# Two hybrid layers: windowed attention, gated matrix-memory recurrence, squared-ReLU feed-forward

A Trainium2 kernel in Tile, and a series of changes to it. Each change is traced through the code, then its result is given.

The kernel keeps the residual stream transposed in eight `xT` tiles (in token order in `xtok` for the last feed-forward part) and streams every weight chunk through `wraw` and `wsp`, splitting it into a high and a low F32R part so that `mm3` forms each product from three matmuls. Each layer runs windowed attention over four blocks of 128 positions, then a recurrence with one decay matrix per head, then gated branch projections, the output projection and a feed-forward part in four slices. TensorE accumulates in six "mm" and two "aux" PSUM banks, ScalarE and VectorE evacuate them, and GpSimd takes masks and some products. Wide intermediates share 2 KiB slots under tag "a" (40, for operands with long lives) and tag "t" (16, for short ones). Each slot passes to the next tile of its tag, in first-write order, once every access to the earlier tile has finished, and the generated semaphores enforce that.

## The inputs

The reference program's inputs, by name, type and shape:

~~~text
x: float32 [1, 512, 1024]
norm_mix: float32 [2, 1024]
w_in: float32 [2, 1024, 4360]
att_q_norm: float32 [2, 64]
att_k_norm: float32 [2, 64]
att_sinks: float32 [2, 8]
m_gate_bias: float32 [2, 8]
m_head_norm: float32 [2, 512]
w_att_branch: float32 [2, 512, 1024]
w_m_branch: float32 [2, 512, 1024]
w_out: float32 [2, 1024, 1024]
norm_ffn: float32 [2, 1024]
w_ff1: float32 [2, 1024, 4096]
w_ff2: float32 [2, 4096, 1024]
~~~

## The kernel

This version passes the check below.

~~~python
from contextlib import ExitStack
import concourse.bass as bass
import concourse.tile as tile
from concourse import mybir
from concourse._compat import with_exitstack
from concourse.masks import make_identity
F32 = mybir.dt.float32
F32R = mybir.dt.float32r
I32 = mybir.dt.int32
AF = mybir.ActivationFunctionType
ALU = mybir.AluOpType
AX = mybir.AxisListType
P = 128
T = 512
NB = T // P
D = 1024
KT = D // P
DFF = 4096
DEPTH = 2
EPS = 1e-6
HQ, HKV, HD = 8, 2, 64
MH, MQK, MV = 4, 64, 128
ROPE = 16
C_Q, C_K, C_V, C_QM, C_VM, C_OM, C_IF, C_G = 0, 512, 640, 768, 1280, 1792, 2304, 2312
NEG = -1.0e30
@with_exitstack
def hybrid_kernel(ctx, tc, x, norm_mix, w_in, att_q_norm, att_k_norm, att_sinks, m_gate_bias,
                  m_head_norm, w_att_branch, w_m_branch, w_out, norm_ffn, w_ff1, w_ff2,
                  rope_cos, rope_sin, out):
    nc = tc.nc
    ve, sc, gp, pe = nc.vector, nc.scalar, nc.gpsimd, nc.tensor
    const = ctx.enter_context(tc.tile_pool(name="const", bufs=1))
    wraw = ctx.enter_context(tc.tile_pool(name="wraw", bufs=4))
    wsp = ctx.enter_context(tc.tile_pool(name="wsp", bufs=4))
    act = ctx.enter_context(tc.tile_pool(name="act", bufs=40))
    tmp = ctx.enter_context(tc.tile_pool(name="tmp", bufs=16))
    sgp = ctx.enter_context(tc.tile_pool(name="sgp", bufs=2))
    mid = ctx.enter_context(tc.tile_pool(name="mid", bufs=1))
    small = ctx.enter_context(tc.tile_pool(name="small", bufs=3))
    psum = ctx.enter_context(tc.tile_pool(name="psum", bufs=6, space=bass.MemoryType.PSUM))
    paux = ctx.enter_context(tc.tile_pool(name="paux", bufs=2, space=bass.MemoryType.PSUM))
    uid = [0]
    def nm(s):
        uid[0] += 1
        return f"{s}_{uid[0]}"
    def slot(dt=F32, shape=(P, T)):
        return act.tile(list(shape), dt, tag="a", name=nm("a"))
    def quad():
        return sgp.tile([P, 4, T], F32, tag="sg", name=nm("sg"))
    def temp(dt=F32):
        return tmp.tile([P, T], dt, tag="t", name=nm("t"))
    def bank(shape=(P, T)):
        return psum.tile(list(shape), F32, tag="mm", name=nm("mm"))
    def aux(shape=(P, T)):
        return paux.tile(list(shape), F32, tag="aux", name=nm("aux"))
    def sm(shape, tag, bufs=None):
        return small.tile(list(shape), F32, tag=tag, name=nm(tag), bufs=bufs)
    def f32(ap):
        return ap.bitcast(F32)
    ident = const.tile([P, P], F32, name="ident")
    make_identity(nc, ident)
    ones = const.tile([P, P], F32, name="ones")
    gp.memset(ones, 1.0)
    tri_u = const.tile([P, P], F32, name="tri_u")
    tri_l = const.tile([P, P], F32, name="tri_l")
    gp.affine_select(out=tri_u, in_=ones, compare_op=ALU.is_ge, fill=0.0, base=0,
                     pattern=[[1, P]], channel_multiplier=-1)
    gp.affine_select(out=tri_l, in_=ones, compare_op=ALU.is_ge, fill=0.0, base=0,
                     pattern=[[-1, P]], channel_multiplier=1)
    neg = const.tile([MH, P], F32, name="neg")
    gp.memset(neg, NEG)
    sel = const.tile([MH, MH, P], F32, name="sel")
    gp.affine_select(out=sel, in_=ones[:MH, 0:1].unsqueeze(2).to_broadcast([MH, MH, P]),
                     compare_op=ALU.is_equal, fill=0.0, base=0,
                     pattern=[[-1, MH], [0, P]], channel_multiplier=1)
    grow = const.tile([40, P], F32, name="grow")
    for l in range(DEPTH):
        nc.gpsimd.dma_start(grow[8 * l:8 * l + 8, :], norm_mix[l].rearrange("(k p) -> k p", p=P))
        nc.gpsimd.dma_start(grow[16 + 8 * l:24 + 8 * l, :], norm_ffn[l].rearrange("(k p) -> k p", p=P))
        nc.gpsimd.dma_start(grow[32 + 4 * l:36 + 4 * l, :], m_head_norm[l].rearrange("(k p) -> k p", p=P))
    gps = aux([P, 40])
    pe.transpose(gps, grow, ident[:40, :40])
    gcol = const.tile([P, 40], F32, name="gcol")
    ve.tensor_copy(gcol, gps)
    def g_mix(l, k):
        return gcol[:, 8 * l + k:8 * l + k + 1]
    def g_ffn(l, k):
        return gcol[:, 16 + 8 * l + k:17 + 8 * l + k]
    def g_head(l, k):
        return gcol[:, 32 + 4 * l + k:33 + 4 * l + k]
    cosx = const.tile([P, NB, ROPE], F32, name="cosx")
    sinx = const.tile([P, NB, ROPE], F32, name="sinx")
    nc.gpsimd.dma_start(cosx, rope_cos.rearrange("(b p) r -> p b r", p=P))
    nc.gpsimd.dma_start(sinx, rope_sin.rearrange("(b p) r -> p b r", p=P))
    gq = const.tile([P, DEPTH, HD], F32, name="gq")
    gk = const.tile([P, DEPTH, HD], F32, name="gk")
    sinks = const.tile([P, DEPTH, HQ], F32, name="sinks")
    gbias = const.tile([P, DEPTH, 2 * MH], F32, name="gbias")
    for dst, src in ((gq, att_q_norm), (gk, att_k_norm), (sinks, att_sinks), (gbias, m_gate_bias)):
        nc.gpsimd.dma_start(dst, src.partition_broadcast(P))
    gqs = const.tile([P, DEPTH, HD], F32, name="gqs")
    ve.tensor_scalar(gqs, gq, HD ** -0.5, None, op0=ALU.mult)
    def chunk(src, width=T):
        with tc.high_priority():
            raw = wraw.tile([P, T], F32, tag="w", name=nm("w"))
            off = 0
            for s in src:
                n = s.shape[1]
                nc.sync.dma_start(raw[:, off:off + n], s)
                off += n
            wh = wsp.tile([P, T], F32R, tag="wh", name=nm("wh"))
            wl = wsp.tile([P, T], F32R, tag="wl", name=nm("wl"))
            sc.activation(wh[:, :off], raw[:, :off], AF.Copy)
            ve.tensor_tensor(wl[:, :off], raw[:, :off], f32(wh[:, :off]), op=ALU.subtract)
        return wh, wl
    def split(src, scale=None, get=lambda: slot(F32R)):
        h, lo = get(), get()
        if scale is None:
            sc.activation(h, src, AF.Copy)
            ve.tensor_tensor(lo, src, f32(h), op=ALU.subtract)
        else:
            sc.activation(h, src, AF.Copy, scale=scale)
            ve.scalar_tensor_tensor(lo, src, scale, f32(h), op0=ALU.mult, op1=ALU.subtract)
        return h, lo
    def mm3(ps, sh, sl, mh, ml, first, last):
        pe.matmul(ps, sh, mh, start=first, stop=False)
        pe.matmul(ps, sh, ml, start=False, stop=False)
        pe.matmul(ps, sl, mh, start=False, stop=last)
    def feat_group(acts, srcs, evac):
        n = len(acts)
        ps = [bank() for _ in range(4)]
        for k in range(n):
            wh, wl = chunk(srcs(k))
            ah, al = acts[k]
            for m in range(4):
                c = slice(m * P, (m + 1) * P)
                mm3(ps[m], wh[:, c], wl[:, c], ah, al, k == 0, k == n - 1)
        with tc.high_priority():
            for m in range(4):
                evac(m, ps[m])
    def tok_group(acts, srcs, evac, width=T):
        n = len(acts)
        ps = [bank() for _ in range(4)]
        for k in range(n):
            wh, wl = chunk(srcs(k))
            ah, al = acts[k]
            for b in range(NB):
                c = slice(b * P, (b + 1) * P)
                mm3(ps[b][:, :width], ah[:, c], al[:, c], wh[:, :width], wl[:, :width],
                    k == 0, k == n - 1)
        with tc.high_priority():
            for b in range(NB):
                evac(b, ps[b][:, :width])
    def rsqrt(dst, v, tag):
        shape = list(v.shape)
        t = sm(shape, tag + "t")
        sc.activation(t, v, AF.Ln)
        sc.activation(dst, t, AF.Exp, scale=-0.5)
        t2 = sm(shape, tag + "u")
        ve.tensor_tensor(t2, dst, dst, op=ALU.mult)
        ve.tensor_tensor(t2, t2, v, op=ALU.mult)
        ve.tensor_scalar(t2, t2, -0.5, 1.5, op0=ALU.mult, op1=ALU.add)
        ve.tensor_tensor(dst, dst, t2, op=ALU.mult)
    class Norm:
        def __init__(self, gain):
            self.gain, self.acts, self.acc = gain, [], None
        def add(self, k, xt):
            self.acts.append(split(xt, self.gain(k)))
            sq = temp()
            sc.activation(sq, xt, AF.Square)
            if self.acc is None:
                self.acc = sq
            else:
                ve.tensor_tensor(self.acc, self.acc, sq, op=ALU.add)
        def finish(self):
            ps = aux([P, NB])
            for b in range(NB):
                pe.matmul(ps[:, b:b + 1], self.acc[:, b * P:(b + 1) * P], ones[:, 0:1],
                          start=True, stop=True)
            v = sm([P, NB], "nv")
            ve.tensor_scalar(v, ps, 1.0 / D, EPS, op0=ALU.mult, op1=ALU.add)
            col = sm([P, NB], "ncol")
            rsqrt(col, v, "nr")
            dg = temp()
            for b in range(NB):
                ve.tensor_scalar(dg[:, b * P:(b + 1) * P], ident, col[:, b:b + 1], None, op0=ALU.mult)
            pb = aux()
            pe.matmul(pb, ones, dg, start=True, stop=True)
            row = temp()
            sc.activation(row, pb, AF.Copy)
            return col, row
    xT = [const.tile([P, T], F32, name=f"xT{k}") for k in range(KT)]
    norm = Norm(lambda k: g_mix(0, k))
    for k2 in range(KT // 2):
        xin = [temp() for _ in range(2)]
        for i in range(2):
            k = 2 * k2 + i
            nc.scalar.dma_start(xin[i].rearrange("p (b c) -> p b c", b=NB),
                                x[0, :, k * P:(k + 1) * P].rearrange("(b p) c -> p b c", p=P))
        for i in range(2):
            k = 2 * k2 + i
            ps = aux()
            for b in range(NB):
                pe.transpose(ps[:, b * P:(b + 1) * P], xin[i][:, b * P:(b + 1) * P], ident)
            ve.tensor_copy(xT[k], ps)
            norm.add(k, xT[k])
    for l in range(DEPTH):
        W = w_in[l]
        def wcols(c0, n):
            return lambda k: [W[k * P:(k + 1) * P, c0:c0 + n]]
        acts = norm.acts
        col_row = [None]
        def inv():
            if col_row[0] is None:
                col_row[0] = norm.finish()
            return col_row[0]
        q_tok = [temp() for _ in range(NB)]
        kvi = mid.tile([P, NB, 264], F32, tag="kvi", name=nm("kvi"))
        def ev_q(b, ps):
            sc.activation(q_tok[b], ps, AF.Copy, scale=inv()[0][:, b:b + 1])
        def ev_kv(b, ps):
            sc.activation(kvi[:, b, :], ps, AF.Copy, scale=inv()[0][:, b:b + 1])
        tok_group(acts, wcols(C_Q, 512), ev_q)
        tok_group(acts, lambda k: [W[k * P:(k + 1) * P, C_K:C_K + 256],
                                   W[k * P:(k + 1) * P, C_IF:C_IF + 8]], ev_kv, width=264)
        col, row = inv()
        ig = sm([P, NB, MH], "ig", 1)
        fg = sm([P, NB, MH], "fg", 1)
        ve.tensor_tensor(ig, kvi[:, :, 256:260],
                         gbias[:, l:l + 1, 0:MH].to_broadcast([P, NB, MH]), op=ALU.add)
        ve.tensor_tensor(fg, kvi[:, :, 260:264],
                         gbias[:, l:l + 1, MH:].to_broadcast([P, NB, MH]), op=ALU.add)
        fa = sm([P, NB, MH], "fa", 1)
        ve.scalar_tensor_tensor(fa, fg, -1.0, fg, op0=ALU.mult, op1=ALU.min)
        sc.activation(fa, fa, AF.Exp)
        fw = sm([P, NB, MH], "fw", 1)
        ve.tensor_scalar(fw, fa, 1.0, None, op0=ALU.add)
        fr = sm([P, NB, MH], "fr", 1)
        ve.tensor_scalar(fr, fw, -1.0, None, op0=ALU.add)
        ve.tensor_tensor(fr, fa, fr, op=ALU.subtract)
        fl = sm([P, NB, MH], "fl", 1)
        sc.activation(fl, fw, AF.Ln)
        ve.tensor_tensor(fl, fl, fr, op=ALU.add)
        lf = sm([P, NB, MH], "lf", 1)
        ve.scalar_tensor_tensor(lf, fg, 0.0, fl, op0=ALU.min, op1=ALU.subtract)
        bps = aux([P, 3 * NB * MH])
        pe.matmul(bps[:, 0:16], tri_u, lf.rearrange("p b h -> p (b h)"), start=True, stop=True)
        pe.matmul(bps[:, 16:32], ones, lf.rearrange("p b h -> p (b h)"), start=True, stop=True)
        for b in range(NB):
            pe.matmul(bps[:MH, 32 + b:33 + b], lf[:, b, :], ones[:, 0:1], start=True, stop=True)
        bl = sm([P, 2, NB, MH], "bl", 1)
        ve.tensor_copy(bl.rearrange("p a b h -> p (a b h)"), bps[:, 0:32])
        gr = sm([MH, NB], "gr", 1)
        ve.tensor_copy(gr, bps[:MH, 32:36])
        acol = sm([P, NB, MH], "acol", 1)
        ve.tensor_tensor(acol, ig, bl[:, 0], op=ALU.subtract)
        bias = sm([P, NB, NB, MH], "bias", 1)
        for s in range(NB):
            ve.tensor_copy(bias[:, s, s, :], acol[:, s, :])
            for t in range(s + 1, NB):
                ve.tensor_tensor(bias[:, s, t, :], bias[:, s, t - 1, :], bl[:, 1, t - 1, :], op=ALU.add)
        aps = aux([MH, T])
        for b in range(NB):
            pe.transpose(aps[:, b * P:(b + 1) * P], acol[:, b, :], ident)
        cm = mid.tile([MH, T], F32, tag="cm", name=nm("cm"))
        mp = sm([MH, NB], "mp", 1)
        ve.memset(mp, 0.0)
        for b in range(NB):
            s_ = slice(b * P, (b + 1) * P)
            ve.tensor_tensor_scan(cm[:, s_], aps[:, s_], neg, mp[:, b:b + 1],
                                  op0=ALU.max, op1=ALU.max)
            if b + 1 < NB:
                ve.tensor_tensor(mp[:, b + 1:b + 2], cm[:, (b + 1) * P - 1:(b + 1) * P],
                                 gr[:, b:b + 1], op=ALU.add)
        cps = aux([P, NB * MH])
        for b in range(NB):
            pe.transpose(cps[:, b * MH:(b + 1) * MH], cm[:, b * P:(b + 1) * P], ident[:MH, :MH])
        em = sm([P, NB, MH], "em", 1)
        ve.tensor_tensor(em.rearrange("p b h -> p (b h)"), cps,
                         bl[:, 0].rearrange("p b h -> p (b h)"), op=ALU.add)
        sc.activation(em, em, AF.Exp, scale=-1.0)
        ssq = sm([P, NB, 10], "ssq", 1)
        for b in range(NB):
            sq = temp()
            gp.tensor_tensor(sq, q_tok[b], q_tok[b], op=ALU.mult)
            ve.tensor_reduce(ssq[:, b, 0:8], sq.rearrange("p (h d) -> p h d", d=HD), axis=AX.X, op=ALU.add)
        sqk = temp()
        gp.tensor_tensor(sqk.rearrange("p (b c) -> p b c", b=NB), kvi[:, :, 0:128], kvi[:, :, 0:128],
                         op=ALU.mult)
        ve.tensor_reduce(ssq[:, :, 8:10], sqk.rearrange("p (b h d) -> p b h d", b=NB, d=HD),
                         axis=AX.X, op=ALU.add)
        ve.tensor_scalar(ssq, ssq, 1.0 / HD, EPS, op0=ALU.mult, op1=ALU.add)
        rqk = sm([P, NB, 10], "rqk", 1)
        rsqrt(rqk, ssq, "rq")
        kT = mid.tile([P, 2, HKV, (NB + 1) * P], F32R, tag="mid10", name=nm("kT"))
        kTh, kTl = kT[:, 0], kT[:, 1]
        ve.memset(f32(kT[:, :, :, 0:P]), 0.0)
        v2 = mid.tile([P, 2, NB * HKV, 2, HD], F32R, tag="mid8", name=nm("v2"))
        vh, vl = v2[:, 0], v2[:, 1]
        for b in range(NB):
            v3 = kvi[:, b, 128:256].rearrange("p (h d) -> p h d", d=HD)
            bs = slice(b * HKV, (b + 1) * HKV)
            for i in range(2):
                sc.activation(vh[:, bs, i, :], v3, AF.Copy)
                ve.tensor_tensor(vl[:, bs, i, :], v3, f32(vh[:, bs, i, :]), op=ALU.subtract)
        def rope(n, xv, b, nh):
            r0 = 0 if nh == HQ else 8
            ve.tensor_tensor(xv, xv, rqk[:, b, r0:r0 + nh].unsqueeze(2).to_broadcast([P, nh, HD]), op=ALU.mult)
            g = gqs if nh == HQ else gk
            ve.tensor_tensor(xv, xv, g[:, l:l + 1, :].to_broadcast([P, nh, HD]), op=ALU.mult)
            t1 = sm([P, nh, ROPE], f"rp{nh}")
            t2 = sm([P, nh, ROPE], f"rq{nh}")
            gp.tensor_tensor(t1, xv[:, :, 0:ROPE], cosx[:, b:b + 1, :].to_broadcast([P, nh, ROPE]), op=ALU.mult)
            gp.tensor_tensor(t2[:, :, 0:8], xv[:, :, 8:16],
                             sinx[:, b:b + 1, 0:8].to_broadcast([P, nh, 8]), op=ALU.mult)
            gp.tensor_tensor(t2[:, :, 8:16], xv[:, :, 0:8],
                             sinx[:, b:b + 1, 8:16].to_broadcast([P, nh, 8]), op=ALU.mult)
            gp.tensor_tensor(xv[:, :, 0:ROPE], t1, t2, op=ALU.add)
        att_acts = [(slot(F32R), slot(F32R)) for _ in range(4)]
        def att_prep(b):
            kv3 = kvi[:, b, 0:128].rearrange("p (h d) -> p h d", d=HD)
            rope("k", kv3, b, HKV)
            ks = temp(F32R)
            ks5 = ks.rearrange("p (a h i d) -> p a h i d", a=2, h=HKV, i=2)
            for i in range(2):
                sc.activation(ks5[:, 0, :, i, :], kv3, AF.Copy)
                ve.tensor_tensor(ks5[:, 1, :, i, :], kv3, f32(ks5[:, 0, :, i, :]), op=ALU.subtract)
            ps = aux()
            for i in range(4):
                pe.transpose(ps[:, i * P:(i + 1) * P], f32(ks[:, i * P:(i + 1) * P]), ident)
            p3 = ps.rearrange("p (a h t) -> p a h t", a=2, h=HKV)
            sc.activation(kTh[:, :, (b + 1) * P:(b + 2) * P], p3[:, 0], AF.Copy)
            sc.activation(kTl[:, :, (b + 1) * P:(b + 2) * P], p3[:, 1], AF.Copy)
            q3 = q_tok[b].rearrange("p (h d) -> p h d", d=HD)
            rope("q", q3, b, HQ)
            qT = []
            for j in range(2):
                qs = temp(F32R)
                qs4 = qs.rearrange("p (h i d) -> p h i d", h=4, i=2)
                sc.activation(qs4[:, :, 0, :], q3[:, 4 * j:4 * j + 4, :], AF.Copy)
                ve.tensor_tensor(qs4[:, :, 1, :], q3[:, 4 * j:4 * j + 4, :], f32(qs4[:, :, 0, :]),
                                 op=ALU.subtract)
                ps = aux()
                for i in range(4):
                    pe.transpose(ps[:, i * P:(i + 1) * P], f32(qs[:, i * P:(i + 1) * P]), ident)
                t = temp(F32R)
                sc.activation(t, ps, AF.Copy)
                qT.append(t)
            return qT
        tri_i = tri_l.bitcast(I32)
        def att_block(b, qT):
            sp = [temp() for _ in range(2)]
            for hp in range(4):
                kv = hp // 2
                ps = aux()
                for i in range(2):
                    h = 2 * hp + i
                    lhs = qT[h // 4][:, (h % 4) * P:(h % 4 + 1) * P]
                    o = ps[:, i * 2 * P:(i + 1) * 2 * P]
                    pe.matmul(o, lhs, kTh[:, kv, b * P:(b + 2) * P], start=True, stop=False)
                    pe.matmul(o, lhs, kTl[:, kv, b * P:(b + 2) * P], start=False, stop=True)
                p4 = ps.rearrange("p (h w k) -> p h w k", h=2, w=2)
                dst = sp[kv][:, (hp % 2) * 2 * P:(hp % 2 + 1) * 2 * P].rearrange("p (h k) -> p h k", h=2)
                if b == 0:
                    ve.memset(dst, NEG)
                else:
                    sc.activation(dst, p4[:, :, 0, :], AF.Copy)
                ve.copy_predicated(dst, tri_i.unsqueeze(1).to_broadcast([P, 2, P]), p4[:, :, 1, :])
            for kv in range(HKV):
                s3 = sp[kv].rearrange("p (h k) -> p h k", h=4)
                m = sm([P, 4], "m")
                ve.tensor_reduce(m, s3, axis=AX.X, op=ALU.max)
                ve.tensor_tensor(m, m, sinks[:, l, 4 * kv:4 * kv + 4], op=ALU.max)
                ve.tensor_tensor(s3, s3, m.unsqueeze(2).to_broadcast([P, 4, P]), op=ALU.subtract)
                es = sm([P, 4], "es")
                ve.tensor_tensor(es, sinks[:, l, 4 * kv:4 * kv + 4], m, op=ALU.subtract)
                sc.activation(sp[kv], sp[kv], AF.Exp)
                sc.activation(es, es, AF.Exp)
                den = sm([P, 4], "den")
                ve.tensor_reduce(den, s3, axis=AX.X, op=ALU.add)
                ve.tensor_tensor(den, den, es, op=ALU.add)
                ve.reciprocal(den, den)
                ve.tensor_tensor(s3, s3, den.unsqueeze(2).to_broadcast([P, 4, P]), op=ALU.mult)
                pt = aux()
                for i in range(4):
                    pe.transpose(pt[:, i * P:(i + 1) * P], sp[kv][:, i * P:(i + 1) * P], ident)
                own = temp()
                parts = []
                if b == 0:
                    parts.append((pt, b))
                else:
                    ve.tensor_tensor(own.rearrange("p (h k) -> p h k", h=4),
                                     pt.rearrange("p (h k) -> p h k", h=4),
                                     tri_u.unsqueeze(1).to_broadcast([P, 4, P]), op=ALU.mult)
                    prev = temp()
                    ve.tensor_tensor(prev, pt, own, op=ALU.subtract)
                    parts += [(own, b), (prev, b - 1)]
                po = aux()
                for n, (src, kb) in enumerate(parts):
                    ph, pl = split(src, get=lambda: temp(F32R))
                    vhb = vh[:, kb * HKV + kv].rearrange("p i d -> p (i d)")
                    vlb = vl[:, kb * HKV + kv].rearrange("p i d -> p (i d)")
                    mm3(po, vhb, vlb, ph, pl, n == 0, n == len(parts) - 1)
                p4 = po.rearrange("p (j i t) -> p j i t", j=2, i=2)
                for i in range(2):
                    r = slice(64 * i, 64 * i + 64)
                    for j in range(2):
                        dh, dl = (a[r, b * P:(b + 1) * P] for a in att_acts[2 * kv + j])
                        sc.activation(dh, p4[r, j, i, :], AF.Copy)
                        ve.tensor_tensor(dl, p4[r, j, i, :], f32(dh), op=ALU.subtract)
        for b in range(NB):
            att_block(b, att_prep(b))
        qk_m = [None] * 4
        def ev_qk(m, ps):
            t = temp()
            ve.tensor_tensor(t, ps, row, op=ALU.mult)
            qk_m[m] = split(t, MQK ** -0.5) if m < 2 else split(t)
        feat_group(acts, wcols(C_QM, 512), ev_qk)
        def gate(g):
            sg = quad()
            def ev(m, ps):
                ve.tensor_tensor(sg[:, m, :], ps, row, op=ALU.mult)
            feat_group(acts, wcols(C_G + 512 * g, 512), ev)
            sc.activation(sg, sg, AF.Sigmoid)
            return sg
        sga = [gate(0), gate(1)]
        vm = mid.tile([P, NB, MH, MV + 1], F32, tag="mid10", name=nm("vm"))
        gp.memset(vm[:, :, :, MV:], 1.0)
        def ev_v(b, ps):
            sc.activation(vm[:, b, :, 0:MV], ps.rearrange("p (h v) -> p h v", h=MH), AF.Copy,
                          scale=col[:, b:b + 1])
        tok_group(acts, wcols(C_VM, 512), ev_v)
        hma = mid.tile([P, NB, T], F32, tag="mid8", name=nm("hm"))
        hm = [hma[:, b, :] for b in range(NB)]
        hss = sm([P, NB, MH], "hss", 1)
        for h in range(MH):
            r = slice(64 * (h % 2), 64 * (h % 2) + 64)
            qh, ql = qk_m[h // 2]
            kh, kl = qk_m[2 + h // 2]
            pb = aux()
            pe.matmul(pb, sel[:, h, :], cm, start=True, stop=True)
            cmb = temp()
            sc.activation(cmb, pb, AF.Copy)
            ws = []
            for s in range(NB):
                n = (NB - s) * P
                e = temp()
                ve.tensor_scalar(e[:, 0:P], cmb[:, s * P:(s + 1) * P], bias[:, s, s, h:h + 1], None, op0=ALU.max)
                sc.activation(e[:, 0:P], e[:, 0:P], AF.Exp, scale=-1.0, bias=bias[:, s, s, h:h + 1])
                for t in range(s + 1, NB):
                    eb = e[:, (t - s) * P:(t - s + 1) * P]
                    sc.activation(eb, cmb[:, t * P:(t + 1) * P], AF.Exp, scale=-1.0,
                                  bias=bias[:, s, t, h:h + 1])
                gp.affine_select(out=e[:, 0:P], in_=e[:, 0:P], compare_op=ALU.is_ge, fill=0.0,
                                 base=0, pattern=[[1, P]], channel_multiplier=-1)
                ps = aux()
                ks = slice(s * P, (s + 1) * P)
                mm3(ps[:, :n], kh[r, ks], kl[r, ks], qh[r, s * P:], ql[r, s * P:], True, True)
                ve.tensor_tensor(e[:, :n], e[:, :n], ps[:, :n], op=ALU.mult)
                ws.append(e)
            for t in range(NB):
                ps = aux([P, MV + 1])
                for s in range(t + 1):
                    pe.matmul(ps, ws[s][:, (t - s) * P:(t - s + 1) * P], vm[:, s, h, :],
                              start=s == 0, stop=s == t)
                dn = sm([P, 1], "dn")
                ve.scalar_tensor_tensor(dn, ps[:, MV:], -1.0, em[:, t, h:h + 1], op0=ALU.mult, op1=ALU.max)
                ve.tensor_tensor(dn, ps[:, MV:], dn, op=ALU.max)
                ve.reciprocal(dn, dn)
                hs = hm[t][:, h * MV:(h + 1) * MV]
                sc.activation(hs, ps[:, :MV], AF.Copy, scale=dn)
                sc.activation(ps[:, :MV], hs, AF.Square, accum_out=hss[:, t, h:h + 1])
        ve.tensor_scalar(hss, hss, 1.0 / MV, EPS, op0=ALU.mult, op1=ALU.add)
        hr = sm([P, NB, MH], "hr", 1)
        rsqrt(hr, hss, "hq")
        for t in range(NB):
            h3 = hm[t].rearrange("p (h v) -> p h v", h=MH)
            ve.tensor_tensor(h3, h3, hr[:, t, :].unsqueeze(2).to_broadcast([P, MH, MV]), op=ALU.mult)
        prod = [None] * KT
        for g in range(2):
            def ev_a(m, ps, g=g):
                prod[4 * g + m] = slot()
                ve.tensor_tensor(prod[4 * g + m], sga[g][:, m, :], ps, op=ALU.mult)
            feat_group(att_acts, lambda k, g=g: [w_att_branch[l, k * P:(k + 1) * P, 512 * g:512 * g + 512]],
                       ev_a)
        sgm = [gate(2), gate(3)]
        def ev_o(b, ps):
            so = temp()
            sc.activation(so, ps, AF.Sigmoid, scale=col[:, b:b + 1])
            ve.tensor_tensor(hm[b], hm[b], so, op=ALU.mult)
        tok_group(acts, wcols(C_OM, 512), ev_o)
        hmT = []
        for f in range(MH):
            ps = aux()
            for b in range(NB):
                pe.transpose(ps[:, b * P:(b + 1) * P], hm[b][:, f * P:(f + 1) * P], ident)
            hmT.append(split(ps, g_head(l, f)))
        mixed = [None] * KT
        for g in range(2):
            def ev_m(m, ps, g=g):
                i = 4 * g + m
                ve.tensor_tensor(sgm[g][:, m, :], sgm[g][:, m, :], ps, op=ALU.mult)
                ve.tensor_tensor(prod[i], prod[i], sgm[g][:, m, :], op=ALU.add)
                mixed[i] = split(prod[i])
            feat_group(hmT, lambda k, g=g: [w_m_branch[l, k * P:(k + 1) * P, 512 * g:512 * g + 512]], ev_m)
        norm = Norm(lambda k, l=l: g_ffn(l, k))
        for g in range(2):
            def ev_x(m, ps, g=g):
                k = 4 * g + m
                ve.tensor_tensor(xT[k], xT[k], ps, op=ALU.add)
                norm.add(k, xT[k])
            feat_group(mixed, lambda k, g=g: [w_out[l, k * P:(k + 1) * P, 512 * g:512 * g + 512]], ev_x)
        final = l == DEPTH - 1
        if final:
            xtok = [[slot() for _ in range(2)] for _ in range(NB)]
            for b in range(NB):
                for g in range(2):
                    ps = aux()
                    for m in range(4):
                        pe.transpose(ps[:, m * P:(m + 1) * P], xT[4 * g + m][:, b * P:(b + 1) * P], ident)
                    sc.activation(xtok[b][g], ps, AF.Copy)
        acts = norm.acts
        rowf = [None]
        nnorm = None if final else Norm(lambda k, l=l: g_mix(l + 1, k))
        for part in range(4):
            u = [None] * 8
            for g in range(2):
                def ev_u(m, ps, g=g):
                    if rowf[0] is None:
                        rowf[0] = norm.finish()[1]
                    r_ = temp()
                    ve.scalar_tensor_tensor(r_, ps, 0.0, rowf[0], op0=ALU.max, op1=ALU.mult)
                    sc.activation(r_, r_, AF.Square)
                    u[4 * g + m] = split(r_)
                c0 = 1024 * part + 512 * g
                feat_group(acts, lambda k, c0=c0: [w_ff1[l, k * P:(k + 1) * P, c0:c0 + 512]], ev_u)
            for g in range(2):
                def src(k, g=g):
                    r0 = 1024 * part + k * P
                    return [w_ff2[l, r0:r0 + P, 512 * g:512 * g + 512]]
                if final:
                    def ev_f(b, ps, g=g):
                        ve.tensor_tensor(xtok[b][g], xtok[b][g], ps, op=ALU.add)
                        if part == 3:
                            nc.sync.dma_start(out[0, b * P:(b + 1) * P, 512 * g:512 * g + 512], xtok[b][g])
                    tok_group(u, src, ev_f)
                else:
                    def ev_y(m, ps, g=g):
                        k = 4 * g + m
                        ve.tensor_tensor(xT[k], xT[k], ps, op=ALU.add)
                        if part == 3:
                            nnorm.add(k, xT[k])
                    feat_group(u, src, ev_y)
        norm = nnorm
_INS = ['x', 'norm_mix', 'w_in', 'att_q_norm', 'att_k_norm', 'att_sinks', 'm_gate_bias', 'm_head_norm',
        'w_att_branch', 'w_m_branch', 'w_out', 'norm_ffn', 'w_ff1', 'w_ff2']
_OUTS = [((1, T, D), 'float32')]
def _rope_tables():
    import numpy as _np
    pos = _np.arange(T, dtype=_np.float32)
    inv_freq = _np.float32(500000.0) ** (-_np.arange(0, ROPE, 2, dtype=_np.float32) / _np.float32(ROPE))
    ang = pos[:, None] * inv_freq[None, :].astype(_np.float32)
    c, s = _np.cos(ang), _np.sin(ang)
    return (_np.concatenate([c, c], 1).astype(_np.float32),
            _np.concatenate([-s, s], 1).astype(_np.float32))
def kernel(**inputs):
    import numpy as _np
    import concourse.bacc as _bacc
    import concourse.tile as _tile
    from concourse import mybir as _mybir
    from concourse.bass_utils import run_bass_kernel_spmd as _run
    nc = _bacc.Bacc("TRN2", target_bir_lowering=False, num_devices=1)
    arrays, args = {}, []
    given = {name: _np.ascontiguousarray(inputs[name]) for name in _INS}
    given["rope_cos"], given["rope_sin"] = _rope_tables()
    for name, a in given.items():
        arrays[f"in_{name}_dram"] = a
        args.append(nc.dram_tensor(f"in_{name}_dram", a.shape, _mybir.dt.from_np(a.dtype), kind="ExternalInput").ap())
    for i, (shape, dtype) in enumerate(_OUTS):
        dt = _mybir.dt.from_np(_np.dtype(dtype))
        args.append(nc.dram_tensor(f"out_{i}_dram", shape, dt, kind="ExternalOutput").ap())
    with _tile.TileContext(nc) as tc:
        hybrid_kernel(tc, *args)
    r = _run(nc, [arrays], core_ids=[0])
    return r.results[0]["out_0_dram"]
~~~

## The check

Each version is built for the chip and then run in the instruction-level simulator with its race detector on. The run must end, and the outputs must be finite and agree with the reference within bounds. A version can fail by a data race (a PSUM bank conflict among them), a semaphore race, a deadlock, NaN or inf, wrong values, a read of memory that it has not written, or a refusal by the build. The simulator fills memory that was never written with NaN and refuses most reads of bytes that still belong to an earlier tile. Tile gives a tile its slot at its first write; tiles of one tag take their slots in the order in which the code first writes them, while other ready work may be reordered; a deadlock over slots is found when the kernel is built.

## Change 1, to the kernel above

~~~diff
--- before.py
+++ after.py
@@ -33,7 +33,7 @@
     wraw = ctx.enter_context(tc.tile_pool(name="wraw", bufs=4))
     wsp = ctx.enter_context(tc.tile_pool(name="wsp", bufs=4))
     act = ctx.enter_context(tc.tile_pool(name="act", bufs=40))
-    tmp = ctx.enter_context(tc.tile_pool(name="tmp", bufs=16))
+    tmp = ctx.enter_context(tc.tile_pool(name="tmp", bufs=14))
     sgp = ctx.enter_context(tc.tile_pool(name="sgp", bufs=2))
     mid = ctx.enter_context(tc.tile_pool(name="mid", bufs=1))
     small = ctx.enter_context(tc.tile_pool(name="small", bufs=3))
@@ -412,7 +412,7 @@
             att_block(b, att_prep(b))
         qk_m = [None] * 4
         def ev_qk(m, ps):
-            t = temp()
+            t = tmp.tile([P, T], F32, tag="ev", name=nm("ev"), bufs=2)
             ve.tensor_tensor(t, ps, row, op=ALU.mult)
             qk_m[m] = split(t, MQK ** -0.5) if m < 2 else split(t)
         feat_group(acts, wcols(C_QM, 512), ev_qk)
~~~

The change cuts the `tmp` pool's default from 16 slots to 14 and gives `t` in `ev_qk` its own tag "ev" with two slots in that pool. Two things are to be checked: whether 14 slots of tag "t" hold every `temp()` tile that must be live at once in `att_block`, and whether each "ev" tile stays intact until both writes of its `split` have read it.

`q_tok` holds four "t" slots from `ev_q`, and `row` holds one until the gates. In `att_prep(0)` the second `t` is written beside three `q_tok`, `row` and the first `t`: 6 tiles. `att_block(0)` writes its second `sp` beside three `q_tok`, `row`, two `qT` and the first `sp`: 8.

From block 1 on, the `qT` pair ends with the score matmuls and `sp[0]` with its transposes. When `pl` of `own` is written, the live set has at most two `q_tok`, `row`, `sp[1]`, `own`, `prev`, `ph` and `pl`, which is 8 of 14. The recurrence needs `row`, `cmb` and four `e`, which is 6.

Each "ev" tile is written by `ve.tensor_tensor(t, ps, row, op=ALU.mult)` and read by both writes of `split`. The third one reuses the first slot only after both reads. Their targets are "a" slots: 16 for `acts`, 8 for `att_acts` and 8 for `qk_m`, 32 of 40. The pool takes (14 + 2) × 2,048 = 32,768 bytes, as 16 slots did.

Verdict: it passes the check.

Result: the version passed the check.

## Change 2, to the kernel above

~~~diff
--- before.py
+++ after.py
@@ -349,7 +349,7 @@
             return qT
         tri_i = tri_l.bitcast(I32)
         def att_block(b, qT):
-            sp = [temp() for _ in range(2)]
+            sp = [slot() for _ in range(2)]
             for hp in range(4):
                 kv = hp // 2
                 ps = aux()
@@ -384,7 +384,7 @@
                 pt = aux()
                 for i in range(4):
                     pe.transpose(pt[:, i * P:(i + 1) * P], sp[kv][:, i * P:(i + 1) * P], ident)
-                own = temp()
+                own = slot()
                 parts = []
                 if b == 0:
                     parts.append((pt, b))
@@ -392,7 +392,7 @@
                     ve.tensor_tensor(own.rearrange("p (h k) -> p h k", h=4),
                                      pt.rearrange("p (h k) -> p h k", h=4),
                                      tri_u.unsqueeze(1).to_broadcast([P, 4, P]), op=ALU.mult)
-                    prev = temp()
+                    prev = slot()
                     ve.tensor_tensor(prev, pt, own, op=ALU.subtract)
                     parts += [(own, b), (prev, b - 1)]
                 po = aux()
~~~

The change takes `sp`, `own` and `prev` in `att_block` from the `act` pool through `slot()` instead of from `tmp` through `temp()`. Two things are to be checked: whether the 40 slots of tag "a" hold these tiles beside `acts` and `att_acts` in first-write order, and whether `own`, which block 0 never writes, neither holds a slot nor is read there.

`acts` is eight pairs, 16 "a" slots, and `att_acts` is four pairs, 8 slots. One block writes two `sp` and, over both `kv`, two `own` and two `prev`. Even with no release inside a block that is 16 + 8 + 6 = 30 of 40. First writes run: the two `sp` of block 0, the `att_acts` halves, then `sp`, `own` and `prev` of each later block. Every `sp`, `own` and `prev` is read only by instructions of its own block. `qk_m` adds 8 after attention, giving 32. The last layer's 16 `acts`, 8 `xtok` and 16 `u` fill 40 only after the last block's tiles have been read.

In block 0 the call `own = slot()` makes a tile that no instruction touches: the branch does `parts.append((pt, b))`, and `split` reads the transposes in `pt`. A slot is given at the first write, so this tile takes none. From block 1 the multiply by `tri_u` writes all 4 × 128 columns of `own` before `prev` and `split` read them. Both `sp` tiles are complete too: four `hp` trips each write 256 columns.

Verdict: it passes the check.

Result: the version passed the check.

## Change 3, to the kernel above

~~~diff
--- before.py
+++ after.py
@@ -281,10 +281,10 @@
         sc.activation(em, em, AF.Exp, scale=-1.0)
         ssq = sm([P, NB, 10], "ssq", 1)
         for b in range(NB):
-            sq = temp()
+            sq = slot()
             gp.tensor_tensor(sq, q_tok[b], q_tok[b], op=ALU.mult)
             ve.tensor_reduce(ssq[:, b, 0:8], sq.rearrange("p (h d) -> p h d", d=HD), axis=AX.X, op=ALU.add)
-        sqk = temp()
+        sqk = slot()
         gp.tensor_tensor(sqk.rearrange("p (b c) -> p b c", b=NB), kvi[:, :, 0:128], kvi[:, :, 0:128],
                          op=ALU.mult)
         ve.tensor_reduce(ssq[:, :, 8:10], sqk.rearrange("p (b h d) -> p b h d", b=NB, d=HD),
@@ -292,11 +292,12 @@
         ve.tensor_scalar(ssq, ssq, 1.0 / HD, EPS, op0=ALU.mult, op1=ALU.add)
         rqk = sm([P, NB, 10], "rqk", 1)
         rsqrt(rqk, ssq, "rq")
-        kT = mid.tile([P, 2, HKV, (NB + 1) * P], F32R, tag="mid10", name=nm("kT"))
-        kTh, kTl = kT[:, 0], kT[:, 1]
-        ve.memset(f32(kT[:, :, :, 0:P]), 0.0)
-        v2 = mid.tile([P, 2, NB * HKV, 2, HD], F32R, tag="mid8", name=nm("v2"))
-        vh, vl = v2[:, 0], v2[:, 1]
+        kTh = mid.tile([P, HKV, (NB + 1) * P], F32R, tag="kTh", name=nm("kTh"))
+        kTl = mid.tile([P, HKV, (NB + 1) * P], F32R, tag="kTl", name=nm("kTl"))
+        ve.memset(f32(kTh[:, :, 0:P]), 0.0)
+        ve.memset(f32(kTl[:, :, 0:P]), 0.0)
+        vh = mid.tile([P, NB * HKV, 2, HD], F32R, tag="vh", name=nm("vh"))
+        vl = mid.tile([P, NB * HKV, 2, HD], F32R, tag="vl", name=nm("vl"))
         for b in range(NB):
             v3 = kvi[:, b, 128:256].rearrange("p (h d) -> p h d", d=HD)
             bs = slice(b * HKV, (b + 1) * HKV)
@@ -320,7 +321,7 @@
         def att_prep(b):
             kv3 = kvi[:, b, 0:128].rearrange("p (h d) -> p h d", d=HD)
             rope("k", kv3, b, HKV)
-            ks = temp(F32R)
+            ks = slot(F32R)
             ks5 = ks.rearrange("p (a h i d) -> p a h i d", a=2, h=HKV, i=2)
             for i in range(2):
                 sc.activation(ks5[:, 0, :, i, :], kv3, AF.Copy)
@@ -335,7 +336,7 @@
             rope("q", q3, b, HQ)
             qT = []
             for j in range(2):
-                qs = temp(F32R)
+                qs = slot(F32R)
                 qs4 = qs.rearrange("p (h i d) -> p h i d", h=4, i=2)
                 sc.activation(qs4[:, :, 0, :], q3[:, 4 * j:4 * j + 4, :], AF.Copy)
                 ve.tensor_tensor(qs4[:, :, 1, :], q3[:, 4 * j:4 * j + 4, :], f32(qs4[:, :, 0, :]),
~~~

The change moves `sq`, `sqk`, `ks` and `qs` to `slot()` and replaces `kT` and `v2` by four `mid` tiles with their own tags, `kTh`, `kTl`, `vh` and `vl`. Two things are to be checked: whether all pools together fit in SBUF with the four new tags beside "mid10" and "mid8", and whether the 40 "a" slots cover the moved tiles beside `acts` and `att_acts`.

The pools ahead of `mid` take, in bytes per partition: `const` 23,840, `wraw` 4 × 2,048, `wsp` 8 × 2,048, `act` 40 × 2,048, `tmp` 16 × 2,048 and `sgp` 2 × 8,192. Together that is 179,488. The Trainium skill, page "SBUF — State Buffer", puts the usable space at about 208 KiB, 212,992 bytes, so about 33,500 remain.

In the kernel above, `kT` shared "mid10" with `vm`, and `v2` shared "mid8" with `hm`; each tag cost only its larger tile. Now "mid10" still needs 8,256 for `vm` and "mid8" 8,192 for `hma`, while `kTh` and `kTl` add 5,120 each, and `vh` and `vl` 4,096 each. With `kvi` at 4,224 and `cm` at 2,048, the pool is 41,152 bytes instead of 24,704. It does not fit, and `small` is still to come.

The "a" slots are no obstacle: `acts` 16, `att_acts` 8, and `sq`, `sqk`, `ks` and `qs` one at a time in code order give 25 of 40. The space for `mid` runs out when the pools are placed.

Verdict: the build refuses it.

Result: the version was refused by the build.

~~~text
ValueError: Not enough space for pool "mid" with 40.1875 kb per partition, max_allocated=0 in MemoryType.SB. There was 32.5625 kb per partition left
  Pool allocated at kernel.py:38
  line 584, in kernel: hybrid_kernel(tc, *args)
~~~

## Change 4, to the kernel above

~~~diff
--- before.py
+++ after.py
@@ -181,18 +181,18 @@
             ve.tensor_scalar(v, ps, 1.0 / D, EPS, op0=ALU.mult, op1=ALU.add)
             col = sm([P, NB], "ncol")
             rsqrt(col, v, "nr")
-            dg = temp()
+            dg = slot()
             for b in range(NB):
                 ve.tensor_scalar(dg[:, b * P:(b + 1) * P], ident, col[:, b:b + 1], None, op0=ALU.mult)
             pb = aux()
             pe.matmul(pb, ones, dg, start=True, stop=True)
-            row = temp()
+            row = slot()
             sc.activation(row, pb, AF.Copy)
             return col, row
     xT = [const.tile([P, T], F32, name=f"xT{k}") for k in range(KT)]
     norm = Norm(lambda k: g_mix(0, k))
     for k2 in range(KT // 2):
-        xin = [temp() for _ in range(2)]
+        xin = [slot() for _ in range(2)]
         for i in range(2):
             k = 2 * k2 + i
             nc.scalar.dma_start(xin[i].rearrange("p (b c) -> p b c", b=NB),
@@ -214,7 +214,7 @@
             if col_row[0] is None:
                 col_row[0] = norm.finish()
             return col_row[0]
-        q_tok = [temp() for _ in range(NB)]
+        q_tok = [slot() for _ in range(NB)]
         kvi = mid.tile([P, NB, 264], F32, tag="kvi", name=nm("kvi"))
         def ev_q(b, ps):
             sc.activation(q_tok[b], ps, AF.Copy, scale=inv()[0][:, b:b + 1])
~~~

The change allocates `dg` and `row` in `Norm.finish`, the input tiles `xin`, and `q_tok` with `slot()` instead of `temp()`. Two things are to be checked: whether the 40 "a" slots hold `q_tok` and `row` beside `acts` and `att_acts` during attention, and whether they hold the row kept in `rowf` beside `acts`, `xtok` and `u` in the last layer's feed-forward part.

During attention "a" holds `acts` 16, `q_tok` 4, `row` 1 and `att_acts` 8, which is 29. `dg` ends with the `pb` matmul, and once `q_tok` is used up `qk_m` makes the count 33. That place holds.

In the last layer `acts` (16) is read by the `w_ff1` groups of all four parts, and `xtok` (8) is updated until `part == 3`. The first `ev_u` stores `norm.finish()[1]` in `rowf`, which every later `ev_u` reads: 25 slots. `u[0]` to `u[6]` bring 39, and the high half of `u[7]` is the 40th. Its low half, written by `ve.tensor_tensor(lo, src, f32(h), op=ALU.subtract)`, needs a 41st.

The `w_ff2` group `g` = 0 holds four "mm" banks until its `k` = 7 matmuls read that low half. Group `g` = 1 also reads every `u` and needs four banks; two of six are left, so its third waits and no `u` is released. Part 1, which would read `acts` and the row, takes its banks after these. `xtok` waits for the same sums. The circle is closed.

Verdict: it deadlocks.

Result: the version deadlocked.

~~~text
DeadlockException: Deadlock detected!
Tile a_2187_10042 (needed by I-10044, InstTensorTensor from kernel.py::120) is waiting for a slot of tag 'a' of pool 'act' (bufs=40); all of that tag's slots are held by a_2032_9402, a_2033_9403, a_2035_9409, a_2036_9410, a_2038_9417, a_2039_9418, a_2041_9425, a_2042_9426, a_2072_9581, a_2073_9582, a_2075_9589, a_2076_9590, a_2078_9597, a_2079_9598, a_2081_9605, a_2082_9606, a_2084_9612, a_2085_9613, a_2086_9614, a_2087_9615, a_2088_9616, a_2089_9617, a_2090_9618, a_2091_9619, a_2135_9839, a_2137_9844, a_2138_9845, a_2140_9851, a_2141_9852, a_2143_9858, a_2144_9859, a_2146_9865, a_2147_9866, a [cut]
[cut]
~~~

## Change 5, to the kernel above

~~~diff
--- before.py
+++ after.py
@@ -464,8 +464,7 @@
                     pe.matmul(ps, ws[s][:, (t - s) * P:(t - s + 1) * P], vm[:, s, h, :],
                               start=s == 0, stop=s == t)
                 dn = sm([P, 1], "dn")
-                ve.scalar_tensor_tensor(dn, ps[:, MV:], -1.0, em[:, t, h:h + 1], op0=ALU.mult, op1=ALU.max)
-                ve.tensor_tensor(dn, ps[:, MV:], dn, op=ALU.max)
+                ve.tensor_tensor(dn, ps[:, MV:], em[:, t, h:h + 1], op=ALU.abs_max)
                 ve.reciprocal(dn, dn)
                 hs = hm[t][:, h * MV:(h + 1) * MV]
                 sc.activation(hs, ps[:, :MV], AF.Copy, scale=dn)
@@ -476,19 +475,29 @@
         for t in range(NB):
             h3 = hm[t].rearrange("p (h v) -> p h v", h=MH)
             ve.tensor_tensor(h3, h3, hr[:, t, :].unsqueeze(2).to_broadcast([P, MH, MV]), op=ALU.mult)
+        def gate(g):
+            sg = quad()
+            def ev(m, ps):
+                ve.tensor_tensor(sg[:, m, :], ps, row, op=ALU.mult)
+            feat_group(acts, wcols(C_G + 512 * g, 512), ev)
+            sc.activation(sg, sg, AF.Sigmoid)
+            return sg
         prod = [None] * KT
         for g in range(2):
-            def ev_a(m, ps, g=g):
+            sg = gate(g)
+            def ev_a(m, ps, g=g, sg=sg):
                 prod[4 * g + m] = slot()
-                ve.tensor_tensor(prod[4 * g + m], sga[g][:, m, :], ps, op=ALU.mult)
+                ve.tensor_tensor(prod[4 * g + m], sg[:, m, :], ps, op=ALU.mult)
             feat_group(att_acts, lambda k, g=g: [w_att_branch[l, k * P:(k + 1) * P, 512 * g:512 * g + 512]],
                        ev_a)
+        so = quad()
+        def ev_o(b, ps):
+            sc.activation(so[:, b, :], ps, AF.Copy, scale=col[:, b:b + 1])
+        tok_group(acts, wcols(C_OM, 512), ev_o)
+        sc.activation(so, so, AF.Sigmoid)
         sgm = [gate(2), gate(3)]
-        def ev_o(b, ps):
-            so = temp()
-            sc.activation(so, ps, AF.Sigmoid, scale=col[:, b:b + 1])
-            ve.tensor_tensor(hm[b], hm[b], so, op=ALU.mult)
-        tok_group(acts, wcols(C_OM, 512), ev_o)
+        for b in range(NB):
+            ve.tensor_tensor(hm[b], hm[b], so[:, b, :], op=ALU.mult)
         hmT = []
         for f in range(MH):
             ps = aux()
@@ -528,7 +537,7 @@
                 def ev_u(m, ps, g=g):
                     if rowf[0] is None:
                         rowf[0] = norm.finish()[1]
-                    r_ = temp()
+                    r_ = slot()
                     ve.scalar_tensor_tensor(r_, ps, 0.0, rowf[0], op0=ALU.max, op1=ALU.mult)
                     sc.activation(r_, r_, AF.Square)
                     u[4 * g + m] = split(r_)
~~~

The change computes `dn` with one `abs_max`, recomputes gates 0 and 1 beside the attention branch, gathers the output gate in a quad `so`, and takes `r_` from `slot()`. Two things are to be checked: whether two "sg" slots serve `so` and both `sgm` quads in first-write order, and whether the 40 "a" slots hold `r_` beside `acts`, `u` and `xtok`.

First writes under "sg" run: the two `sga` quads, the recomputed gates 0 and 1, `so`, `gate(2)`, `gate(3)`. The `sga` quads end with their own sigmoid, and gates 0 and 1 each end with their `ev_a`. `so` and `gate(2)` then fill both slots, and `gate(3)` waits for `so`. The last readers of `so` are the four `ve.tensor_tensor(hm[b], hm[b], so[:, b, :], op=ALU.mult)`, which need only `hm` and the sigmoid, so they can run while `gate(3)` waits. Two slots suffice.

In the last layer "a" holds 16 for `acts`, read until part 3, and 8 for `xtok`. `u[0]` to `u[6]` take 14, giving 38. For `u[7]`, `r_` takes the 39th slot and the high half the 40th. The low half needs a 41st.

The write of that low half is the last reader of `r_`, so `r_` cannot leave first. Every `u` is read by both `w_ff2` groups: the first holds four "mm" banks until `k` = 7 reads `u[7]`, and the second gets two of six. Part 1 comes behind both, so `acts` and `xtok` stay as well.

Verdict: it deadlocks.

Result: the version deadlocked.

~~~text
DeadlockException: Deadlock detected!
Tile a_2297_10622 (needed by I-10624, InstTensorTensor from kernel.py::120) is waiting for a slot of tag 'a' of pool 'act' (bufs=40); all of that tag's slots are held by a_2142_9982, a_2143_9983, a_2145_9989, a_2146_9990, a_2148_9997, a_2149_9998, a_2151_10005, a_2152_10006, a_2182_10161, a_2183_10162, a_2185_10169, a_2186_10170, a_2188_10177, a_2189_10178, a_2191_10185, a_2192_10186, a_2194_10192, a_2195_10193, a_2196_10194, a_2197_10195, a_2198_10196, a_2199_10197, a_2200_10198, a_2201_10199, a_2247_10424, a_2248_10425, a_2250_10431, a_2251_10432, a_2253_10438, a_2254_10439, a_2256_10445, a_ [cut]
[cut]
~~~

## Change 6, to the kernel above

~~~diff
--- before.py
+++ after.py
@@ -192,7 +192,7 @@
     xT = [const.tile([P, T], F32, name=f"xT{k}") for k in range(KT)]
     norm = Norm(lambda k: g_mix(0, k))
     for k2 in range(KT // 2):
-        xin = [temp() for _ in range(2)]
+        xin = [slot() for _ in range(2)]
         for i in range(2):
             k = 2 * k2 + i
             nc.scalar.dma_start(xin[i].rearrange("p (b c) -> p b c", b=NB),
@@ -214,7 +214,7 @@
             if col_row[0] is None:
                 col_row[0] = norm.finish()
             return col_row[0]
-        q_tok = [temp() for _ in range(NB)]
+        q_tok = [slot() for _ in range(NB)]
         kvi = mid.tile([P, NB, 264], F32, tag="kvi", name=nm("kvi"))
         def ev_q(b, ps):
             sc.activation(q_tok[b], ps, AF.Copy, scale=inv()[0][:, b:b + 1])
~~~

The change allocates the input tiles `xin` and the four `q_tok` tiles with `slot()` instead of `temp()`. Two things are to be checked: whether the 40 "a" slots hold `q_tok` beside `acts`, `att_acts` and any `u` tiles still unreleased from the previous layer, and whether each `xin` tile gets its slot in first-write order among the splits that `norm.add` writes.

`acts` takes 16 "a" slots, `q_tok` 4, `att_acts` 8 and later `qk_m` 8: 36 of 40 even if no `q_tok` were released. As for `u` in layer 1, the activation that writes `q_tok[0]` reads sums over all eight `acts` pairs. The last four pairs come from `ev_y` of `g` = 1, which reads the four banks whose matmuls were the final readers of every `u`. The banks of `g` = 0 fed the first four pairs in the same way. So all 16 `u` tiles are finished before a `q_tok` asks for a slot.

The `xin` order is two loads, then the splits of two `k`, four times: 8 `xin` and 16 split tiles. That is 24 first writes in all, so none waits for a slot even without a release. Each `xin` is written whole by its DMA and read by four transposes, and the generated semaphores put these after the load.

The later peak, 16 `acts`, 8 `xtok` and 16 `u`, still fits 40. Every `q_tok` was last read in `att_prep`, and `row` and `dg` remain "t" tiles.

Verdict: it passes the check.

Result: the version passed the check.
